# A change to a kernel

A Trainium2 kernel in Tile for eight cores. Each change is traced through the code before it is run; then its result is given, and at the end why.

## The inputs

From the reference program:

~~~python
D_MODEL = 1024
BATCH = 1
SEQ = 256
DEPTH = 2
D_MIX = D_MODEL
HG_HEADS = 4
HG_WIDTH = D_MIX // 4
HG_HEAD_DIM = HG_WIDTH // HG_HEADS
HG_KEY_DIM = 64
HG_CHUNK = 16
LRU_WIDTH = D_MIX // 4
LRU_BLOCKS = 4
LRU_BLOCK_DIM = LRU_WIDTH // LRU_BLOCKS
CONV_WIDTH = 4
LRU_C = 8.0
DA_WIDTH = D_MIX - HG_WIDTH - LRU_WIDTH
DA_HEADS = 4
DA_HEAD_DIM = DA_WIDTH // (2 * DA_HEADS)
Q_BLOCK = 128
D_FF = 3584
N_EXPERTS = 8
TOP_K = 2
N_DENSE = (DEPTH + 1) // 2
N_MOE = DEPTH // 2
DN_ALPHA = (2.0 * DEPTH) ** 0.25
DN_BETA = (8.0 * DEPTH) ** -0.25
EPS = 1e-5
PROJ_SIZES = (HG_HEADS * HG_KEY_DIM, HG_HEADS * HG_KEY_DIM, HG_WIDTH, HG_WIDTH,
              LRU_WIDTH, LRU_WIDTH, DA_WIDTH, DA_WIDTH, DA_WIDTH)
PROJ_SPLITS = tuple(sum(PROJ_SIZES[:i + 1]) for i in range(len(PROJ_SIZES) - 1))
D_PROJ = sum(PROJ_SIZES)
kernel_name = 'hybrid_hgrn2_rglru_diffattn_moe_deepnorm'
~~~

The reference program's inputs, by name, type and shape, before any split over the cores:

~~~text
x: bfloat16 [1, 256, 1024]
w_in: bfloat16 [2, 1024, 3072]
w_out: bfloat16 [2, 1024, 1024]
hg_lb_logits: bfloat16 [2, 256]
hg_norm_g: bfloat16 [2, 256]
lru_conv_w: bfloat16 [2, 4, 256]
lru_conv_b: bfloat16 [2, 256]
lru_wa: bfloat16 [2, 4, 64, 64]
lru_ba: bfloat16 [2, 256]
lru_wx: bfloat16 [2, 4, 64, 64]
lru_bx: bfloat16 [2, 256]
lru_lambda: bfloat16 [2, 256]
da_lq1: bfloat16 [2, 64]
da_lk1: bfloat16 [2, 64]
da_lq2: bfloat16 [2, 64]
da_lk2: bfloat16 [2, 64]
da_norm_g: bfloat16 [2, 512]
ln1_g: bfloat16 [2, 1024]
ln1_b: bfloat16 [2, 1024]
ln2_g: bfloat16 [2, 1024]
ln2_b: bfloat16 [2, 1024]
ffn_wg: bfloat16 [1, 1024, 3584]
ffn_wu: bfloat16 [1, 1024, 3584]
ffn_wd: bfloat16 [1, 3584, 1024]
router_w: bfloat16 [1, 1024, 8]
moe_wg: bfloat16 [1, 8, 1024, 3584]
moe_wu: bfloat16 [1, 8, 1024, 3584]
moe_wd: bfloat16 [1, 8, 3584, 1024]
~~~

## The kernel

This version passes the check below. Parts that the changes do not touch are left out, as marked.

~~~python
import math
import ml_dtypes
import numpy as np
import concourse.bass as bass
from concourse import mybir
from concourse.dve_ops import TENSOR_MUL_SAT
BF = mybir.dt.bfloat16
F32 = mybir.dt.float32
ACT = mybir.ActivationFunctionType
ALU = mybir.AluOpType
AX = mybir.AxisListType
GROUPS = [list(range(8))]
ALPHA = float((2.0 * 2) ** 0.25)
EPS = 1e-5
EMAX = 2.0 ** 60
H4 = ("core_b", "hbm")
ALL8 = ("core_a", "core_b", "hbm")
def input_shard_spec():
    return {
# ... lines 20 to 29 left out
        "ffn_wg": (None, None, ALL8),
        "ffn_wu": (None, None, ALL8),
        "ffn_wd": (None, ALL8, None),
# ... lines 33 to 36 left out
def _level_tables():
    u = np.arange(128)
    mats, masks = [], []
    for L in (64, 32, 16, 8, 4, 2, 1):
        A = np.zeros((128, 128), np.float32)
        M = np.zeros((128, 128), np.float32)
        for t in range(128):
            blk = t // (2 * L) * 2 * L
            mid = blk + L
            if t >= mid:
                A[mid:t + 1, t] = 1.0
                M[blk:mid, t] = 1.0
            else:
                A[t + 1:mid, t] = 1.0
        mats.append(A)
        masks.append(M)
    pre_q = (u[:, None] <= u[None, :]).astype(np.float32)
    pre_k = (u[:, None] > u[None, :]).astype(np.float32)
    return mats, masks, pre_q, pre_k
def _const_tables():
    bf = ml_dtypes.bfloat16
    mats, masks, pre_q, pre_k = _level_tables()
    ident = np.eye(128, dtype=np.float32)
    upper = (np.arange(128)[:, None] < np.arange(128)[None, :]).astype(np.float32)
    iota = np.broadcast_to(np.arange(256, dtype=np.float32) - 256.0, (128, 256))
    q = np.arange(128)[:, None]
# ... lines 63 to 69 stand in the diff
    out = outs[0]
    V, S, G, T = nc.vector, nc.scalar, nc.gpsimd, nc.tensor
    keep_np, mix_np = _const_tables()
    keep_d = nc.inline_tensor(keep_np, name="tbl_keep")
    mix_d = nc.inline_tensor(mix_np, name="tbl_mix")
    S.preload_act_table_set("natural_log_exp_and_others")
    pid = nc.partition_id()
    hh = pid % 4
    role = pid // 4
    rh = (pid // 4) * (pid % 4)
    ET = mybir.EngineType
# ... lines 81 to 83 left out
    with st:
        cst = st.enter_context(tc.sbuf_pool(name="cst", bufs=1))
        moew = st.enter_context(tc.sbuf_pool(name="moew", bufs=1))
        wts = st.enter_context(tc.sbuf_pool(name="wts", bufs=1))
# ... lines 88 to 90 left out
        def ps(shape, dtype=F32, name="ps"):
            return psum_box[0].tile(shape, dtype, tag="ps", name=name)
        BLK = 14336
        OFF_FG, OFF_FU, OFF_FD, OFF_WO, OFF_WI, OFF_TBL = 0, 7168, 14336, 22528, 30720, 43008
        dmas = []
        def load(dst, src, lag=None):
            d = nc.sync.dma_start(out=dst, in_=src)
            if lag and len(dmas) >= lag:
                tc.add_manual_dep(d.ins, dmas[-lag].ins.name, SYNC, reason="bounded queue")
            dmas.append(d)
            return d
        def w_in_tile(l):
            return wts.tile([128, 8, 704], BF, name=f"w_in{l}", offset=OFF_WI)
# ... lines 104 to 121 stand in the diff
            load(w[:, 0, :], src[bass.ds(64 * hh + 512 * role + 64 * rh, 128), :], lag)
            load(w[:, 1, :], src[bass.ds(64 * hh + 256, 128), :], lag)
            return w
        xin = moew.tile([128, 2, 1024], BF, name="xin", offset=7 * BLK)
        com = cst.tile([128, 768], BF, name="com")
# ... lines 127 to 140 stand in the diff
        iota = com[:, 256:512]
# ... lines 142 to 148 stand in the diff
        onesb = cst.tile([128, 128], BF, name="onesb")
        zerob = cst.tile([128, 128], BF, name="zerob")
        onesf = cst.tile([128, 128], F32, name="onesf")
        epsc = cst.tile([128, 1], F32, name="epsc")
        rows = moew.tile([128, 128], BF, name="rows", offset=6 * BLK)
        rowl = moew.tile([128, 128], BF, name="rowl", offset=6 * BLK + 512)
        V.memset(rows[:], 0.0)
        V.memset(rowl[:], 0.0)
        V.memset(ones64[:], 1.0 / 64)
        V.memset(ones128[:], 1.0 / 128)
        V.memset(ones1k[:], 1.0 / 1024)
        V.memset(onesb[:], 1.0)
# ... lines 161 to 166 stand in the diff
        lbl = moew.tile([128, 2, 64], BF, name="lbl", offset=6 * BLK + 256)
        rw = cst.tile([128, 8, 8], BF, name="rw")
        q, q2 = nc.gpsimd, nc.scalar
        q.dma_start(out=rows[32:40, 0:64], in_=ins["lru_conv_w"][:, :, :].rearrange("l j c -> (l j) c"))
        q.dma_start(out=rows[40:42, 0:64], in_=ins["lru_conv_b"][:, :])
        q2.dma_start(out=rows[0:2, 0:64], in_=ins["lru_ba"][:, :])
        q2.dma_start(out=rows[0:2, 64:128], in_=ins["lru_bx"][:, :])
        q2.dma_start(out=rows[2:4, 0:64], in_=ins["lru_lambda"][:, :])
        q.dma_start(out=rows[42:44, 0:64], in_=ins["hg_lb_logits"][:, :])
        q.dma_start(out=gwt[0:64, :, 0:64], in_=ins["lru_wa"][:, 0].rearrange("l i j -> i l j"))
        q.dma_start(out=gwt[64:128, :, 64:128], in_=ins["lru_wx"][:, 0].rearrange("l i j -> i l j"))
        q2.dma_start(out=rows[4:6, :], in_=ins["da_norm_g"][:, :])
        q2.dma_start(out=rows[6:8, 0:64], in_=ins["hg_norm_g"][:, :])
        for i, n in enumerate(("da_lq1", "da_lk1", "da_lq2", "da_lk2")):
            q.dma_start(out=rows[8 + 2 * i:10 + 2 * i, 0:64], in_=ins[n][:, :])
        for i, n in enumerate(("ln1_g", "ln1_b", "ln2_g", "ln2_b")):
            q.dma_start(out=rowl[16 * i:16 * i + 16, :], in_=ins[n][:, :].rearrange("l (t c) -> (l t) c", c=128))
        q.dma_start(out=lbl[:], in_=ins["hg_lb_logits"][:, :].unsqueeze(0).broadcast_to([128, 2, 64]))
        q.dma_start(out=rw[:], in_=ins["router_w"][0].rearrange("(k p) e -> p k e", p=128))
        ag = act.tile([128, 8, 256], BF, name="ag")
        agv = ag[:].rearrange("p s (k t) -> p s k t", k=8)
        x2 = act.tile([128, 2, 8, 128], BF, name="x2")
        psum_cm = tc.psum_pool(name="psA", bufs=8)
        psum_box[0] = psum_cm.__enter__()
        def warm(n):
            pw_ = ps([128, 256], name="warm")
            for _ in range(n):
# ... lines 194 to 200 stand in the diff
                for j in range(4):
                    kt = g * 4 + j
                    T.transpose(pt[:, j, :], xin[:, h, kt * 128:(kt + 1) * 128], ident)
                if g == 0:
                    V.tensor_copy(x2[:, h, 0:4, :], pt[:])
                else:
                    S.copy(x2[:, h, 4:8, :], pt[:])
        def split():
            V.tensor_copy(x2[:, 0].rearrange("p k (s t) -> p k s t", s=4), agv[:, 0:4].rearrange("p s k t -> p k s t"))
            d1, s1 = x2[:, 1].rearrange("p k (s t) -> p k s t", s=4), agv[:, 4:8].rearrange("p s k t -> p k s t")
            S.copy(d1[:, 0:4], s1[:, 0:4])
# ... lines 212 to 219 stand in the diff
        tl = cst.tile([128, 8], F32, name="tl")
        lb = cst.tile([128, 64], F32, name="lb")
        lp = cst.tile([128, 4], F32, name="lp")
        wdiag = [cst.tile([128, 4, 128], BF, name=f"wdiag{l}") for l in range(2)]
        def col(i, p0=0, p1=128):
            return cols[p0:p1, i:i + 1]
# ... lines 226 to 278 stand in the diff
        def load_block(kind, e):
            b = place[kind, e]
            pool, off = (moew, BLK * b) if b < 8 else (wts, BLK * (b - 8))
            if kind == "d":
                t_ = pool.tile([128, 7, 1024], BF, name=f"m{kind}{e}", offset=off)
                src = ins["moe_wd"][0, e].rearrange("(c p) d -> p c d", p=128)
            else:
                t_ = pool.tile([128, 8, 896], BF, name=f"m{kind}{e}", offset=off)
                src = ins["moe_wg" if kind == "g" else "moe_wu"][0, e].rearrange("(k p) f -> p k f", p=128)
            mw[kind, e] = t_
            for c in range(t_.shape[1]):
                load(t_[:, c, :], src[:, c, :], LAG)
        def exchange(dst, src, **how):
            with tc.collective(replica_groups=GROUPS, shared_outs=[dst], sems=1) as cc:
                (r,) = cc.sems
                inc = cc.remote_dma_broadcast_einops(dst, src, remote_sem=r, **how)
                cc.wait_inc(r, inc, acquire=[dst])
        def a2a(dst, src):
            exchange(dst[:], src[:], rearrange="R p S c -> S p R c")
        def allgather(dst8, src):
            exchange(dst8, src, repeat="R p c -> S p R c")
# ... lines 300 to 304 left out
        def pack(send, quarter, src, eng):
            dst = send[:].rearrange("p s (k t) -> p k s t", k=8)[:, 2 * quarter:2 * quarter + 2, :, :]
            s_ = src.rearrange("p k (s t) -> p k s t", s=8)
            if eng == 0:
                V.tensor_copy(dst, s_)
            else:
                S.copy(dst, s_)
        def mixer(l, pool, send):
            W = w_in[l]
            f_ = [pool.tile([128, 256], F32, name=f"f{i}") for i in range(7)]
            b_ = [pool.tile([128, n], BF, name=f"b{i}") for i, n in enumerate((1024, 1024, 1024, 256, 264, 256, 256, 128, 512))]
            OT = pool.tile([128, 256], BF, name="OT")
            mx = pool.tile([128, 8], F32, name="mx")
            M = act.tile([128, 8, 256], BF, tag="recv", name="scr")[:].rearrange("p a b -> p (a b)")
# ... lines 319 to 323 left out
            else:
                def mv(k):
                    return agv[:, :, k, :]
                def ov(ap):
                    return ap.rearrange("p (a t) -> p a t", a=8)
            def proj(name, c0, n):
                p_ = ps([n, 256], name=name)
                for k in range(8):
                    T.matmul(ov(p_[:]), W[:, k, c0:c0 + n], mv(k), start=(k == 0), stop=(k == 7))
                return p_
            def tokens(name, cols_of):
                p_ = ps([128, 2, 128], name=name)
                for h in range(2):
                    for k in range(8):
                        rhs = cols_of(k)
                        o_ = p_[:, h, :] if len(rhs.shape) == 2 else p_[:, h, :].rearrange("p (a c) -> p a c", a=2)
                        T.matmul(o_, x2[:, h, k, :], rhs, start=(k == 0), stop=(k == 7))
                return p_
            def project_out(parts):
                for g in range(4):
                    p_ = ps([128, 2, 256], name="pwo")
                    for j in range(2):
                        d = (2 * g + j) * 128
                        for n, (w, o) in enumerate(parts):
                            T.matmul(p_[:, j, :], w[:, d:d + 128], o, start=(n == 0), stop=(n == len(parts) - 1))
                    pack(send, g, p_[:], g % 2)
# ... lines 350 to 358 stand in the diff
                V.tensor_scalar(e1v[:, 0], e1v[:, 0], EMAX, None, ALU.min)
                pf = proj("pf", 0, 128)
                if l == 0:
                    S.activation(nl, e1v[:, 0], ACT.Ln, bias=1.0)
                else:
                    V.tensor_tensor(e1v[:, 1], e1v[:, 0], lb[:].unsqueeze(1).broadcast_to([128, 2, 64]), ALU.mult)
                    S.activation(e1[:], e1[:], ACT.Ln, bias=1.0)
                    V.tensor_tensor(nl, e1v[:, 0], e1v[:, 1], ALU.subtract)
# ... lines 367 to 463 stand in the diff
                    T.matmul(sc[c][:, 0:128], ident, maskz[:, 128:256], start=True, stop=False)
                    T.matmul(sc[c][:, 0:128], qk[r0:r1, 0:128], qk[r0:r1, 256:384], start=False, stop=True)
                    T.matmul(sc[c][:, 128:384], ident, maskz, start=True, stop=False)
                    T.matmul(sc[c][:, 128:384], qk[r0:r1, 128:256], qk[r0:r1, 256:512], start=False, stop=True)
# ... lines 468 to 476 stand in the diff
                                     bias=mx[:, 2 * c + b:2 * c + b + 1], accum_out=mx[:, 4 + 2 * c + b:5 + 2 * c + b])
                for c in range(2):
# ... lines 479 to 530 stand in the diff
            a2a(recv, send)
            warm(22)
            pr = ps([128, 256], name="pr")
            for r in range(8):
                T.matmul(pr[:], ident, recv[:, r, :], start=(r == 0), stop=(r == 7))
            y = act.tile([128, 256], F32, tag="y", bufs=2, name="y")
            V.scalar_tensor_tensor(y[:], xo[:], ALPHA, pr[:], ALU.mult, ALU.add)
            yb = act.tile([128, 8, 2, 32], BF, tag="yb", name="yb")
            y3 = y[:].rearrange("p (k t) -> p k t", k=8)
            S.activation(yb[:, :, 1, :], y3, ACT.Square)
            V.tensor_copy(yb[:, :, 0, :], y3)
            pst = ps([128, 64], name="pst")
            for k in range(8):
                T.matmul(pst[:], ones1k[:], yb[:, k, :, :].rearrange("p a t -> p (a t)"), start=(k == 0), stop=(k == 7))
            if not last:
                warm(30)
            m2 = act.tile([128, 32], F32, tag="m2", bufs=2, name="m2")
            S.activation(m2[:], pst[:, 0:32], ACT.Square)
            V.tensor_tensor(m2[:], pst[:, 32:64], m2[:], ALU.subtract)
            V.tensor_scalar(m2[:], m2[:], 0.0, None, ALU.max)
            V.tensor_tensor(y3, y3, pst[:, 0:32].unsqueeze(1).broadcast_to([128, 8, 32]), ALU.subtract)
            S.activation(m2[:], m2[:], ACT.Ln, bias=epsc[:])
            prs = ps([128, 32], name="prs")
            S.activation(prs[:], m2[:], ACT.Exp, scale=-0.5)
            gi = 32 * (n - 1) + 8 * l
            bi = gi + 16
            gb = lnc[:, gi:gi + 8].unsqueeze(2).broadcast_to([128, 8, 32])
            bb = lnc[:, bi:bi + 8].unsqueeze(2).broadcast_to([128, 8, 32])
            V.tensor_tensor(y3, y3, gb, ALU.mult)
            V.tensor_tensor(y3, y3, prs[:].unsqueeze(1).broadcast_to([128, 8, 32]), ALU.mult)
            xn = act.tile([128, 256], BF, tag="xn", bufs=2, name="xn")
            V.tensor_tensor(xn[:].rearrange("p (k t) -> p k t", k=8), y3, bb, ALU.add)
            if not last:
# ... lines 564 to 588 stand in the diff
        load_ffn()
        send = new_send()
        with tc.sbuf_pool(name="mx0", bufs=1) as pool:
            mixer(0, pool, send)
        w_in[1] = w_in_tile(1)
        w_in_load(w_in[1], 1, "ABCDE", LAG)
        w_out.append(w_out_load(1, LAG))
        load_block("g", 0)
        load_block("u", 0)
        late_params()
        xn, xo = reduce_ln(send, 1, 0, xo)
        S.preload_act_table_set("silu_and_others")
        allgather(ag[:], xn[:])
        w_in_dup(w_in[1], G)
        for kind, e in (("g", 1), ("u", 1), ("d", 0)):
            load_block(kind, e)
        send = new_send()
# ... lines 606 to 613 left out
        send = new_send()
# ... lines 615 to 622 left out
        with tc.sbuf_pool(name="moe", bufs=1) as pool, tc.psum_pool(name="psAcc", bufs=1) as psacc:
            plg = ps([128, 2, 8], name="plg")
            for h in range(2):
                for k in range(8):
                    T.matmul(plg[:, h, :], x2[:, h, k, :], rw[:, k, :], start=(k == 0), stop=(k == 7))
            xt = act.tile([128, 2, 1024], BF, tag="recv", name="xt")
            m8 = pool.tile([128, 2, 8], F32, name="m8")
            for h in range(2):
                V.max(m8[:, h, :], plg[:, h, :])
            mine = plg[:, :, bass.ds(role * 4, 4)]
            selb = pool.tile([128, 2, 4], BF, name="selb")
            V.tensor_tensor(selb[:], mine, m8[:, :, 1:2].broadcast_to([128, 2, 4]), ALU.is_ge)
            lo = pool.tile([128, 2, 5], F32, name="lo")
            V.tensor_tensor(lo[:, :, 0:4], mine, m8[:, :, 0:1].broadcast_to([128, 2, 4]), ALU.subtract)
            V.tensor_tensor(lo[:, :, 4:5], m8[:, :, 1:2], m8[:, :, 0:1], ALU.subtract)
            S.activation(lo[:], lo[:], ACT.Exp)
            S.preload_act_table_set("silu_and_others")
            ptx = []
            for h in range(2):
                ptx.append(ps([128, 1024], BF, name="ptx"))
                for k in range(8):
                    T.transpose(ptx[h][:, 128 * k:128 * k + 128], x2[:, h, k, :], ident)
                if h == 0:
                    ppos = ps([128, 3, 4], name="ppos")
# ... lines 647 to 654 left out
            V.scalar_tensor_tensor(pos[:], selb[:], -256.0, ppos[:, 0:2, :], ALU.mult, ALU.add)
            V.tensor_copy(xt[:, 0, :], ptx[0][:])
            S.copy(xt[:, 1, :], ptx[1][:])
            rT, rS, rV = {}, {}, {}
            def load_count(eng, out_, e, pats):
                r_ = eng.value_load(cnt[0:1, e:e + 1], min_val=1, max_val=256)
                regs_ = [eng.shape_register(len(pats) * e + i) for i in range(len(pats))]
                eng.move_shape(regs_, [[f(r_) for f in pat] for _, pat in pats])
                for (key, _), s_ in zip(pats, regs_):
                    out_[key, e] = s_
# ... lines 665 to 682 left out
            for g in range(4):
                T.matmul(acc[g][:].rearrange("p a t -> p (a t)"), zerob[:], com[:, 0:512], start=True, stop=False)
            count(0)
            cw = pool.tile([128, 2, 1], F32, name="cw")
            V.tensor_scalar(cw[:], lo[:, :, 4:5], 1.0, None, ALU.add)
            V.reciprocal(cw[:], cw[:])
            V.tensor_tensor(lo[:, :, 0:4], lo[:, :, 0:4], cw[:].broadcast_to([128, 2, 4]), ALU.mult)
            cwb = pool.tile([128, 2, 4, 2], BF, name="cwb")
            V.tensor_copy(cwb[:, :, :, 0], lo[:, :, 0:4])
            V.tensor_tensor(cwb[:, :, :, 1], lo[:, :, 0:4], cwb[:, :, :, 0], ALU.subtract)
# ... lines 693 to 696 left out
            xgs = [act.tile([128, 8, 256], BF, tag="send", name="xgA"), wts.tile([128, 8, 256], BF, name="xgB", offset=OFF_TBL)]
            hm = [pool.tile([128, 7, 256], BF, name=f"hm{i}") for i in range(2)]
            def gather(e):
                P = Ps[e]
                xg = xgs[e % 2]
                for g in range(4):
                    pgx = ps([128, 2, 256], name="pgx")
# ... lines 704 to 708 left out
                    dst = xg[:, 2 * g:2 * g + 2, :]
                    if g % 2:
                        V.tensor_copy(shp(dst, rV["pair", e]), shp(pgx[:], rV["pair", e]))
                    else:
                        S.activation(shp(dst, rS["pair", e]), shp(pgx[:], rS["pair", e]), ACT.Copy)
# ... lines 714 to 716 left out
                ppt = ps([128, 2, 256], BF, name="ppt")
                pcw = ps([128, 2, 2], name="pcw")
                for s_ in range(2):
                    for h in range(2):
                        T.transpose(ppt[:, s_, 128 * h:128 * h + 128], P[:, h, 128 * s_:128 * s_ + 128], ident)
                for s_ in range(2):
                    for h in range(2):
                        T.matmul(pcw[:, s_, :], P[:, h, 128 * s_:128 * s_ + 128], cwb[:, h, e, :], start=(h == 0), stop=(h == 1))
                V.tensor_copy(PT[:, e], ppt[:])
                V.reduce_sum(cws[:, e, :], pcw[:], axis=AX.X)
            def up_gate(e):
                wg_, wu_, xg, h_ = mw["g", e], mw["u", e], xgs[e % 2], hm[e % 2]
# ... lines 729 to 747 left out
            def down(e):
                w_, h_ = mw["d", e], hm[e % 2]
                for g in range(4):
                    p_ = ps([128, 2, 256], name="pdn")
# ... lines 752 to 755 left out
                    dst = yT[:, 2 * g:2 * g + 2, :]
# ... lines 757 to 760 left out
            def slots(e):
# ... lines 762 to 769 left out
                for g in range(2):
# ... lines 771 to 773 left out
                    dst = ysl[:, 1, 512 * g:512 * g + 512].rearrange("p (j t) -> p j t", j=4)
# ... lines 775 to 821 left out
~~~

## The check

Each version is built for the chip and then run in the instruction-level simulator with its race detector on. The run must end, and the outputs must be finite and agree with the reference within bounds. A version can fail by a data race, a semaphore race, a deadlock, NaN or inf, wrong values, a read of memory that it has not written, or a refusal by the build. The simulator fills memory that was never written with NaN and refuses most reads of bytes that still belong to an earlier tile. Tile gives a tile its slot at its first write; tiles of one tag take their slots in the order in which the code first writes them, while other ready work may be reordered; a deadlock over slots is found when the kernel is built.

## Change 1, to the kernel above

~~~diff
--- before.py
+++ after.py
@@ -63,7 +63,7 @@
     k = np.arange(128)[None, :]
     causal = np.where(k <= q, 0.0, -1e30)
     keep = np.concatenate([ident, upper, iota, np.zeros((128, 128)), causal], axis=1)
-    mix = np.concatenate(mats[:4] + [pre_k] + mats[4:] + [pre_q] + masks, axis=1)
+    mix = np.concatenate(mats[:4] + [pre_k] + mats[4:] + [pre_q] + masks[3:], axis=1)
     return keep.astype(bf), mix.astype(bf)
 def kernel(tc, ins, outs):
     nc = tc.nc
@@ -104,18 +104,18 @@
         def w_in_load(w, l, which, lag=None):
             src = ins["w_in"][l].rearrange("(k p) c -> p k c", p=128)
             plan = {
-                "A": (64, 256 + 64 * hh + 2304 * role + 64 * rh, 128),
-                "B": (192, 512 + 64 * hh + 1536 * role + 64 * rh, 128),
-                "C": (384, 64 * hh + 1536 * role + 64 * rh, 128),
+                "A": (64, 256 + 64 * hh + 1792 * role + 64 * rh, 128),
+                "B": (192, 512 + 64 * hh + 1024 * role + 64 * rh, 128),
+                "C": (384, 64 * hh + 2560 * role + 64 * rh, 128),
                 "D": (576, 768 + 64 * hh + 256 * role, 64),
                 "E": (640, 1280 + 64 * hh, 64),
             }
             for c in which:
                 dst, off, n = plan[c]
                 load(w[:, :, dst:dst + n], src[:, :, bass.ds(off, n)], lag)
-        def w_in_dup(w, eng):
-            for (dst, frm) in ((0, 64), (512, 576), (320, 384)):
-                eng.tensor_copy(w[:, :, dst:dst + 64], w[:, :, frm:frm + 64])
+        def w_in_dup(w, eng, dsts=(0, 512, 320)):
+            for dst in dsts:
+                eng.tensor_copy(w[:, :, dst:dst + 64], w[:, :, dst + 64:dst + 128])
         def w_out_load(l, lag=None):
             w = wts.tile([128, 2, 1024], BF, name=f"w_out{l}", offset=OFF_WO + 4096 * l)
             src = ins["w_out"][l]
@@ -127,14 +127,14 @@
         S.dma_start(out=com[:, 0:128], in_=keep_d[:, 0:128])
         load(xin[:, 0, :], ins["x"][0, 0:128, :])
         load(xin[:, 1, :], ins["x"][0, 128:256, :])
-        mixt = wts.tile([128, 2048], BF, name="mixt", offset=OFF_TBL)
+        mixt = wts.tile([128, 1664], BF, name="mixt", offset=OFF_TBL)
         w_in = [w_in_tile(0), None]
         w_in_load(w_in[0], 0, "AB")
         w_in_load(w_in[0], 0, "DC")
         load(mixt[:, 0:1152], mix_d[:, 0:1152])
         w_in_load(w_in[0], 0, "E")
         load(com[:, 128:768], keep_d[:, 128:768])
-        load(mixt[:, 1152:2048], mix_d[:, 1152:2048])
+        load(mixt[:, 1152:1664], mix_d[:, 1152:1664])
         w_out = [w_out_load(0)]
         ident = com[:, 0:128]
         upper = com[:, 128:256]
@@ -142,7 +142,7 @@
         maskz = com[:, 512:768]
         a_low = mixt[:, 0:512]
         a_up = [mixt[:, 512:1024], mixt[:, 640:1152]]
-        masks = mixt[:, 1152:2048]
+        masks = mixt[:, 1152:1664]
         ones64 = cst.tile([64, 64], BF, name="ones64")
         ones128 = cst.tile([128, 128], BF, name="ones128")
         ones1k = cst.tile([128, 128], BF, name="ones1k")
@@ -161,6 +161,8 @@
         V.memset(zerob[:], 0.0)
         V.memset(onesf[:], 1.0)
         V.memset(epsc[:], EPS)
+        lnq = cst.tile([128, 1], F32, name="lnq")
+        V.memset(lnq[:], math.log(0.25))
         gwt = cst.tile([128, 2, 128], BF, name="gwt")
         V.memset(gwt[:], 0.0)
         gates_w = [gwt[:, l, :] for l in range(2)]
@@ -194,7 +196,7 @@
                 T.matmul(pw_[:], onesb[:], filler[:], start=True, stop=True)
         filler = cst.tile([128, 256], BF, name="filler")
         V.memset(filler[:], 0.0)
-        warm(12)
+        warm(7)
         for h in range(2):
             for g in range(2):
                 pt = ps([128, 4, 128], BF, name="xT")
@@ -212,8 +214,7 @@
             V.tensor_copy(d1[:, 4:8], s1[:, 4:8])
         xo = act.tile([128, 256], F32, name="xo")
         V.tensor_copy(xo[:].rearrange("p (a k t) -> p a k t", a=1, k=8), x2[:, bass.ds(role, 1), :, bass.ds(hh * 32, 32)])
-        warm(24)
-        w_in_dup(w_in[0], V)
+        warm(12)
         cols = cst.tile([128, 48], F32, name="cols")
         lnc = cst.tile([128, 64], F32, name="lnc")
         prm = cst.tile([128, 16], F32, name="prm")
@@ -226,53 +227,59 @@
         def conv_diag(l):
             for j in range(4):
                 V.tensor_scalar(wdiag[l][:, j, :], ident, col(32 + 4 * l + j), None, ALU.mult)
-        def params():
+        def param_cols():
             V.tensor_copy(rows[32:44, 64:128], rows[32:44, 0:64])
             prow = ps([128, 128], BF, name="prow")
             T.transpose(prow[:], rows[:], ident)
             V.tensor_copy(cols[:], prow[:, 0:48])
+        def params():
+            param_cols()
+            conv_diag(0)
+            V.tensor_scalar(prm[:, 0:2], cols[:, 0:2], 0.5, None, ALU.mult)
             V.tensor_tensor(lp[:, 0:2], cols[:, 8:10], cols[:, 10:12], ALU.mult)
             V.tensor_tensor(lp[:, 2:4], cols[:, 12:14], cols[:, 14:16], ALU.mult)
-            V.tensor_tensor(tl[:, 2:3], cols[:, 43:44], cols[:, 42:43], ALU.subtract)
-            V.tensor_scalar(tl[:, 0:2], cols[:, 2:4], -1.0, None, ALU.mult)
             plam = ps([128, 4], name="plam")
             T.matmul(plam[:], onesf[:], lp[:], start=True, stop=True)
-            conv_diag(0)
-            V.tensor_scalar(prm[:, 0:2], cols[:, 0:2], -1.0, None, ALU.mult)
-            S.activation(tl[:, 0:3], tl[:, 0:3], ACT.Exp)
+            S.activation(tl[:, 0:2], cols[:, 2:4], ACT.Exp, scale=-1.0)
             S.activation(tl[:, 4:8], plam[:], ACT.Exp)
-            V.tensor_scalar(tl[:, 0:3], tl[:, 0:3], EMAX, None, ALU.min)
-            S.activation(tl[:, 0:3], tl[:, 0:3], ACT.Ln, bias=1.0)
+            V.tensor_scalar(tl[:, 0:2], tl[:, 0:2], EMAX, None, ALU.min)
+            S.activation(tl[:, 0:2], tl[:, 0:2], ACT.Ln, bias=1.0)
+        def params_rest():
             for l in range(2):
                 li = 0.8 - 0.6 * math.exp(-0.3 * l)
                 V.tensor_tensor(prm[:, 8 + l:9 + l], tl[:, 6 + l:7 + l], tl[:, 4 + l:5 + l], ALU.subtract)
                 V.tensor_scalar(prm[:, 8 + l:9 + l], prm[:, 8 + l:9 + l], -li, None, ALU.add)
                 V.tensor_scalar(prm[:, 10 + l:11 + l], cols[:, 4 + l:5 + l], 1.0 - li, None, ALU.mult)
-            V.tensor_scalar(prm[:, 2:4], tl[:, 0:2], -8.0, None, ALU.mult)
-            V.tensor_scalar(prm[:, 4:6], tl[:, 0:2], -16.0, None, ALU.mult)
-            V.tensor_scalar(prm[:, 6:7], tl[:, 2:3], -1.0, None, ALU.mult)
+            V.tensor_scalar(prm[:, 2:4], tl[:, 0:2], -4.0, None, ALU.mult)
+            V.tensor_scalar(prm[:, 4:6], tl[:, 0:2], -8.0, None, ALU.mult)
         def late_params():
+            V.tensor_tensor(tl[:, 2:3], cols[:, 43:44], cols[:, 42:43], ALU.subtract)
+            V.tensor_tensor(lb[:], lbl[:, 0, :], lbl[:, 1, :], ALU.subtract)
+            S.activation(tl[:, 2:3], tl[:, 2:3], ACT.Exp)
+            S.activation(lb[:], lb[:], ACT.Exp)
+            V.tensor_scalar(tl[:, 2:3], tl[:, 2:3], EMAX, None, ALU.min)
             conv_diag(1)
-            V.tensor_tensor(lb[:], lbl[:, 0, :], lbl[:, 1, :], ALU.subtract)
-            S.activation(lb[:], lb[:], ACT.Exp)
+            S.activation(tl[:, 2:3], tl[:, 2:3], ACT.Ln, bias=1.0)
             V.tensor_scalar(lb[:], lb[:], 1.0, EMAX, ALU.add, ALU.min)
             V.reciprocal(lb[:], lb[:])
             prow = ps([128, 128], BF, name="prow")
             T.transpose(prow[:], rowl[:], ident)
             V.tensor_copy(lnc[:], prow[:, 0:64])
-        params()
+            V.tensor_scalar(prm[:, 6:7], tl[:, 2:3], -1.0, None, ALU.mult)
         LAG = 3
-        fwg = wts.tile([128, 8, 448], BF, name="fwg", offset=OFF_FG)
-        fwu = wts.tile([128, 8, 448], BF, name="fwu", offset=OFF_FU)
-        fwd = wts.tile([112, 4, 1024], BF, name="fwd", offset=OFF_FD)
+        fgu = wts.tile([128, 8, 2, 448], BF, name="fgu", offset=OFF_FG)
+        fgh = cst.tile([128, 8, 2, 64], BF, name="fgh")
+        fwd = wts.tile([128, 4, 1024], BF, name="fwd", offset=OFF_FD)
         def load_ffn():
-            for t_, n in ((fwg, "ffn_wg"), (fwu, "ffn_wu")):
+            for i, n in enumerate(("ffn_wg", "ffn_wu")):
                 src = ins[n][0].rearrange("(k p) f -> p k f", p=128)
                 for k2 in range(4):
-                    load(t_[:, 2 * k2:2 * k2 + 2, :], src[:, 2 * k2:2 * k2 + 2, :], LAG)
-            src = ins["ffn_wd"][0].rearrange("(c p) d -> p c d", p=112)
-            for c in range(4):
-                load(fwd[:, c, :], src[:, c, :], LAG)
+                    load(fgu[:, 2 * k2:2 * k2 + 2, i, :], src[:, 2 * k2:2 * k2 + 2, :], LAG)
+                G.tensor_copy(fgh[:, :, i, :], fgu[:, :, i, 0:64])
+            src = ins["ffn_wd"][0]
+            load(fwd[64:128, 3, :], src[0:64, :], LAG)
+            for c in range(3):
+                load(fwd[:, c, :], src[64 + 128 * c:192 + 128 * c, :], LAG)
         place = {("g", 0): 0, ("u", 0): 1, ("g", 1): 2, ("u", 1): 3, ("d", 0): 4, ("g", 2): 5, ("u", 2): 6, ("d", 1): 7,
                  ("g", 3): 8, ("u", 3): 9, ("d", 2): 10, ("d", 3): 0}
         mw = {}
@@ -350,9 +357,11 @@
             with tc.If(pid < 4) as arm:
                 ek, e1, eq, eg, gt, rs = (f_[i] for i in range(6))
                 E, QE, KE = ([b_[i][:, 512 * b:512 * b + 512].rearrange("p (s t) -> p s t", s=4) for b in range(2)] for i in range(3))
-                kk, nv, qq, sq, slb = b_[3], b_[4], b_[5], b_[6], b_[8]
+                kk, nv, qq, sq = b_[3], b_[4], b_[5], b_[6]
                 nl = nv[:, 0:128].rearrange("p (h c) -> p h c", h=2)
                 vi = nv[:, 128:256].rearrange("p (h c) -> p h c", h=2)
+                if l == 0:
+                    w_in_dup(W, V, (0,))
                 ptm = tokens("ptm", lambda k: W[:, k, 64:320].rearrange("p (a c) -> p a c", a=2)[:, :, 0:64])
                 e1v = e1[:].rearrange("p (a h c) -> p a h c", a=2, h=2)
                 S.activation(e1v[:, 0], ptm[:, :, 0:64], ACT.Exp, scale=-1.0)
@@ -367,97 +376,112 @@
                 V.tensor_copy(vi, ptm[:, :, 64:128])
                 S.activation(ek[:], pf[:], ACT.Exp)
                 V.tensor_scalar(ek[:], ek[:], EMAX, None, ALU.min)
-                pq = proj("pq", 320, 128)
+                if l == 0:
+                    w_in_dup(W, V, (320,))
+                else:
+                    pg = proj("pg", 576, 64)
                 pD = []
                 for b in range(2):
                     p_ = ps([128, 512], name="pD")
                     T.matmul(p_[0:64, :], nl[:, b, :], a_low, start=True, stop=True)
                     T.matmul(p_[64:128, :], nl[:, b, :], a_up[b], start=True, stop=True)
                     pD.append(p_)
-                pg = proj("pg", 576, 64)
-                warm(10)
+                pq = proj("pq", 320, 128)
+                if l == 0:
+                    pg = proj("pg", 576, 64)
+                    param_cols()
+                cmb = ps([128, 3, 128], name="cmb")
+                T.matmul(cmb[:].rearrange("p a t -> p (a t)"), zerob[:], com[:, 0:384], start=True, stop=False)
+                warm(8)
                 S.activation(ek[:], ek[:], ACT.Ln, bias=1.0)
-                S.activation(eq[:], pq[:], ACT.Exp, scale=-1.0)
-                V.tensor_scalar(eq[:], eq[:], EMAX, None, ALU.min)
                 if l == 0:
                     S.activation(kk[:], ek[:], ACT.Exp, scale=-1.0)
                 else:
                     S.activation(kk[:], ek[:], ACT.Exp, scale=-1.0, bias=prm[:, 6:7])
                 S.activation(E[0], pD[0][:].rearrange("p (s t) -> p s t", s=4), ACT.Exp, scale=-1.0)
+                S.activation(eq[:], pq[:], ACT.Exp, scale=-1.0)
+                V.tensor_scalar(eq[:], eq[:], EMAX, None, ALU.min)
+                V.tensor_tensor(KE[0], kk[:, 0:128].unsqueeze(1).broadcast_to([128, 4, 128]), E[0], ALU.mult)
+                S.activation(E[1], pD[1][:].rearrange("p (s t) -> p s t", s=4), ACT.Exp, scale=-1.0)
                 S.activation(eq[:], eq[:], ACT.Ln, bias=1.0)
                 S.activation(eq[:], eq[:], ACT.Exp, scale=-1.0)
-                V.tensor_tensor(KE[0], kk[:, 0:128].unsqueeze(1).broadcast_to([128, 4, 128]), E[0], ALU.mult)
+                V.tensor_tensor(KE[1], kk[:, 128:256].unsqueeze(1).broadcast_to([128, 4, 128]), E[1], ALU.mult)
                 V.tensor_tensor(qq[:], pq[:], eq[:], ALU.mult)
-                S.activation(E[1], pD[1][:].rearrange("p (s t) -> p s t", s=4), ACT.Exp, scale=-1.0)
                 V.tensor_tensor(QE[0], qq[:, 0:128].unsqueeze(1).broadcast_to([128, 4, 128]), E[0], ALU.mult)
                 S.activation(eg[0:64, :], pg[:], ACT.Exp, scale=-1.0)
+                V.tensor_tensor(QE[1], qq[:, 128:256].unsqueeze(1).broadcast_to([128, 4, 128]), E[1], ALU.mult)
                 V.tensor_scalar(eg[0:64, :], eg[0:64, :], EMAX, None, ALU.min)
-                V.tensor_tensor(KE[1], kk[:, 128:256].unsqueeze(1).broadcast_to([128, 4, 128]), E[1], ALU.mult)
-                V.tensor_tensor(QE[1], qq[:, 128:256].unsqueeze(1).broadcast_to([128, 4, 128]), E[1], ALU.mult)
-                lo, up, dg = [], [], ps([128, 2, 128], name="sdg")
+                S.activation(eg[0:64, :], eg[0:64, :], ACT.Ln, bias=1.0)
+                S.activation(eg[0:64, :], eg[0:64, :], ACT.Exp, scale=-1.0)
+                lv, dg = [], ps([128, 2, 128], name="sdg")
                 for b in range(2):
-                    s_ = ps([128, 4, 128], name="slo")
-                    for j in range(4):
-                        T.matmul(s_[:, j, :], KE[b][0:64, j, :], QE[b][0:64, j, :], start=True, stop=True)
-                    lo.append(s_)
-                    T.matmul(dg[:, b, :], kk[0:64, 128 * b:128 * b + 128], qq[0:64, 128 * b:128 * b + 128], start=True, stop=True)
-                    s_ = ps([128, 4, 128], name="sup")
+                    s_ = ps([128, 4, 128], name="slv")
+                    T.matmul(s_[:, 0, :], KE[b][0:64, 3, :], QE[b][0:64, 3, :], start=True, stop=True)
                     for j in range(3):
                         i = j + 1 - b
-                        T.matmul(s_[:, j, :], KE[b][64:128, i, :], QE[b][64:128, i, :], start=True, stop=True)
+                        T.matmul(s_[:, j + 1, :], KE[b][64:128, i, :], QE[b][64:128, i, :], start=True, stop=True)
+                    lv.append(s_)
+                    T.matmul(dg[:, b, :], kk[0:64, 128 * b:128 * b + 128], qq[0:64, 128 * b:128 * b + 128], start=True, stop=True)
+                    for j, L in enumerate((64, 32, 16)):
+                        for u in range(0, 128, 2 * L):
+                            T.matmul(cmb[u:u + L, b, u + L:u + 2 * L], KE[b][0:64, j, u:u + L], QE[b][0:64, j, u + L:u + 2 * L],
+                                     start=False, stop=False)
                     if b == 1:
-                        T.matmul(s_[:, 3, :], KE[0][64:128, 0, :], QE[1][64:128, 3, :], start=True, stop=True)
-                    up.append(s_)
-                mk = masks.rearrange("p (s t) -> p s t", s=7)
-                Mb = [M[:, 0:896].rearrange("p (s t) -> p s t", s=7), M[:, 896:1792].rearrange("p (s t) -> p s t", s=7)]
-                Md = M[:, 1792:2048].rearrange("p (s t) -> p s t", s=2)
-                Mp = b_[7]
-                S.activation(eg[0:64, :], eg[0:64, :], ACT.Ln, bias=1.0)
-                S.activation(eg[0:64, :], eg[0:64, :], ACT.Exp, scale=-1.0)
-                V.tensor_tensor(Mb[0][:, 0:4, :], lo[0][:], mk[:, 0:4, :], ALU.mult)
-                S.copy(slb[:], lo[1][:].rearrange("p s t -> p (s t)"))
-                V.tensor_tensor(Mb[0][:, 4:7, :], up[0][:, 0:3, :], mk[:, 4:7, :], ALU.mult)
-                S.copy(Mp[:], up[1][:, 3, :])
+                        T.matmul(cmb[:, 2, :], KE[0][64:128, 0, :], QE[1][64:128, 3, :], start=False, stop=True)
+                mk = masks.rearrange("p (s t) -> p s t", s=4)
+                Mb = [M[:, 512 * b:512 * b + 512].rearrange("p (s t) -> p s t", s=4) for b in range(2)]
+                Mc = M[:, 1024:1408].rearrange("p (s t) -> p s t", s=3)
+                Md = M[:, 1408:1664].rearrange("p (s t) -> p s t", s=2)
+                V.tensor_tensor(Mb[0], lv[0][:], mk, ALU.mult)
+                V.tensor_tensor(Mb[1], lv[1][:], mk, ALU.mult)
+                S.copy(Mc, cmb[:])
                 V.tensor_tensor(Md, dg[:], ident.unsqueeze(1).broadcast_to([128, 2, 128]), ALU.mult)
-                V.tensor_tensor(Mb[1][:, 4:7, :], up[1][:, 0:3, :], mk[:, 4:7, :], ALU.mult)
-                V.tensor_tensor(Mb[1][:, 0:4, :], slb[:].rearrange("p (s t) -> p s t", s=4), mk[:, 0:4, :], ALU.mult)
                 V.scalar_tensor_tensor(gt[0:64, :], pg[:], col(6 + l, 0, 64), eg[0:64, :], ALU.mult, ALU.mult)
                 po = ps([64, 2, 128], name="po")
+                parts = [[(vi[:, b, :], Mb[b][:, j, :]) for j in range(4)] for b in range(2)]
+                parts[1] += [(vi[:, 0, :], Mc[:, 2, :])]
                 for b in range(2):
-                    mid = [(vi[:, b, :], Mb[b][:, j, :]) for j in range(7)]
-                    seq = mid + [(vi[:, b, :], Md[:, b, :])]
-                    if b == 1:
-                        seq = [(vi[:, 0, :], Mp[:]), (vi[:, 1, :], Md[:, 1, :])] + mid[4:] + mid[:4]
-                    for n, (v_, m_) in enumerate(seq):
-                        T.matmul(po[:, b, :], v_, m_, start=(n == 0), stop=(n == len(seq) - 1))
+                    parts[b] += [(vi[:, b, :], Mc[:, b, :]), (vi[:, b, :], Md[:, b, :])]
+                    for n, (v_, m_) in enumerate(parts[b]):
+                        T.matmul(po[:, b, :], v_, m_, start=(n == 0), stop=(n == len(parts[b]) - 1))
                 pof = po[:].rearrange("p b t -> p (b t)")
                 S.activation(sq[0:64, :], pof, ACT.Square)
                 pm = ps([64, 256], name="pm")
                 T.matmul(pm[:], ones64[:], sq[0:64, :], start=True, stop=True)
-                warm(10)
+                warm(7)
                 V.tensor_tensor(gt[0:64, :], pof, gt[0:64, :], ALU.mult)
                 S.activation(rs[0:64, :], pm[:], ACT.Ln, bias=epsc[0:64, :])
                 S.activation(rs[0:64, :], rs[0:64, :], ACT.Exp, scale=-0.5)
                 V.tensor_tensor(OT[0:64, :], rs[0:64, :], gt[0:64, :], ALU.mult)
                 project_out([(w_out[l][0:64, 0, :], OT[0:64, :])])
             with arm.Else():
+                if l == 1:
+                    S.preload_act_table_set("exp_and_others")
                 sg, aa, uu, ix, hs, gl, rd = f_
                 pp, wt, vt, xp, xc, sd = b_[0], b_[2], b_[3], b_[4], b_[5], b_[6]
                 qk, dgl = b_[1][:, 0:512], b_[1][:, 512:1024].rearrange("p (j t) -> p j t", j=4)
                 OL = b_[2][:, 512:768]
                 V.memset(OL[64:128, :], 0.0)
+                if l == 0:
+                    w_in_dup(W, V, (512,))
+                V.memset(xp[:, 0:4], 0.0)
+                pk = proj("pk", 64, 128)
+                S.copy(qk[:, 256:512], pk[:])
+                pq = proj("pq", 192, 128)
+                V.tensor_copy(qk[:, 0:256], pq[:])
                 pl = proj("pl", 512, 128)
-                V.memset(xp[:, 0:4], 0.0)
                 V.tensor_copy(xp[:, 4:260], pl[:])
-                pk = proj("pk", 192, 128)
-                S.copy(qk[:, 256:512], pk[:])
-                pq = proj("pq", 384, 128)
-                V.tensor_copy(qk[:, 0:256], pq[:])
+                if l == 0:
+                    params()
+                    S.preload_act_table_set("exp_and_others")
+                plg = proj("plg", 640, 64)
+                S.activation(gl[0:64, :], plg[:], ACT.Square)
                 pc = ps([128, 256], name="pc")
                 for j in range(4):
                     T.matmul(pc[:], wdiag[l][:, j, :], xp[:, j + 1:j + 257], start=(j == 0), stop=(j == 3))
                 S.activation(xc[:], pc[:], ACT.Identity, bias=col(40 + l))
-                plg = proj("plg", 640, 64)
+                V.tensor_scalar(gl[0:64, :], gl[0:64, :], 0.044715, 1.0, ALU.mult, ALU.add)
+                V.tensor_tensor(gl[0:64, :], plg[:], gl[0:64, :], ALU.mult)
                 sc = [ps([128, 384], name=f"sc{c}") for c in range(2)]
                 for c in range(2):
                     r0, r1 = 64 * c, 64 * c + 64
@@ -468,9 +492,10 @@
                     if c == 0:
                         pgt = ps([128, 256], name="pgt")
                         T.matmul(pgt[:], gates_w[l], xc[:], start=True, stop=True)
-                S.activation(sg[:], pgt[:], ACT.Exp, scale=-1.0, bias=prm[:, l:l + 1])
-                pv = tokens("pv", lambda k: W[:, k, 64:192])
-                warm(8)
+                S.activation(sg[:], pgt[:], ACT.Tanh, scale=0.5, bias=prm[:, l:l + 1])
+                S.activation(gl[0:64, :], gl[0:64, :], ACT.Tanh, scale=math.sqrt(2.0 / math.pi))
+                pv = tokens("pv", lambda k: W[:, k, 384:512])
+                warm(6)
                 def softmax(c):
                     for b, (a0, a1) in enumerate(((0, 128), (128, 384))):
                         S.activation(pp[:, 384 * c + a0:384 * c + a1], sc[c][:, a0:a1], ACT.Exp, scale=0.125,
@@ -479,52 +504,43 @@
                     V.reduce_max(mx[:, 2 * c:2 * c + 1], sc[c][:, 0:128], axis=AX.X)
                     V.reduce_max(mx[:, 2 * c + 1:2 * c + 2], sc[c][:, 128:384], axis=AX.X)
                     V.tensor_scalar(mx[:, 2 * c:2 * c + 2], mx[:, 2 * c:2 * c + 2], -0.125, None, ALU.mult)
-                    if c == 0:
-                        V.tensor_scalar(sg[:], sg[:], EMAX, None, ALU.min)
-                        S.activation(sg[:], sg[:], ACT.Ln, bias=1.0)
-                        S.activation(sg[:], sg[:], ACT.Exp, scale=-1.0)
-                softmax(0)
-                S.activation(aa[0:64, :], sg[0:64, :], ACT.Exp, scale=prm[0:64, 2 + l:3 + l])
-                S.activation(uu[0:64, :], sg[0:64, :], ACT.Exp, scale=prm[0:64, 4 + l:5 + l])
-                softmax(1)
+                    softmax(c)
+                if l == 0:
+                    params_rest()
+                S.activation(aa[0:64, :], sg[0:64, :], ACT.Exp, scale=prm[0:64, 2 + l:3 + l], bias=prm[0:64, 2 + l:3 + l])
+                S.activation(uu[0:64, :], sg[0:64, :], ACT.Exp, scale=prm[0:64, 4 + l:5 + l], bias=prm[0:64, 4 + l:5 + l])
+                S.preload_act_table_set("natural_log_exp_and_others")
                 V.tensor_copy(vt[:], pv[:].rearrange("p h c -> p (h c)"))
-                V.tensor_scalar(uu[0:64, :], uu[0:64, :], 1.0, -1e-18, ALU.subtract, ALU.min)
-                V.tensor_tensor(ix[0:64, :], sg[64:128, :], xc[64:128, :], ALU.mult)
-                S.activation(uu[0:64, :], uu[0:64, :], ACT.Ln, scale=-1.0)
-                S.activation(uu[0:64, :], uu[0:64, :], ACT.Exp, scale=0.5)
-                S.activation(gl[0:64, :], plg[:], ACT.Square)
                 V.reciprocal(mx[:, 4:8], mx[:, 4:8])
                 for b in range(2):
                     V.tensor_scalar(dgl[:, b, :], ident, mx[:, 4 + b:5 + b], None, ALU.mult)
                     V.tensor_scalar(dgl[:, 2 + b, :], ident, mx[:, 6 + b:7 + b], prm[:, 8 + l:9 + l], ALU.mult, ALU.mult)
+                V.tensor_scalar(uu[0:64, :], uu[0:64, :], 1.0, -1e-18, ALU.subtract, ALU.min)
+                S.activation(uu[0:64, :], uu[0:64, :], ACT.Ln, scale=-1.0)
+                S.activation(uu[0:64, :], uu[0:64, :], ACT.Exp, scale=0.5, bias=lnq[0:64, :])
                 pw = ps([128, 3, 128], name="pw")
                 for j, b in enumerate((0, 1, 1)):
                     for c in range(2):
                         T.matmul(pw[:, j, :], pp[:, 384 * c + 128 * j:384 * c + 128 * j + 128], dgl[:, 2 * c + b, :],
                                  start=(c == 0), stop=(c == 1))
-                V.tensor_tensor(uu[0:64, :], uu[0:64, :], ix[0:64, :], ALU.mult)
+                V.scalar_tensor_tensor(ix[0:64, :], sg[64:128, :], 1.0, xc[64:128, :], ALU.add, ALU.mult)
                 V.tensor_copy(wt[:, 0:384], pw[:].rearrange("p j t -> p (j t)"))
                 po = ps([128, 2, 128], name="po")
                 T.matmul(po[:, 0, :], vt[:, 0:128], wt[:, 0:128], start=True, stop=True)
                 T.matmul(po[:, 1, :], vt[:, 0:128], wt[:, 128:256], start=True, stop=False)
                 T.matmul(po[:, 1, :], vt[:, 128:256], wt[:, 256:384], start=False, stop=True)
                 pof = po[:].rearrange("p b t -> p (b t)")
-                V.tensor_scalar(gl[0:64, :], gl[0:64, :], 0.044715, 1.0, ALU.mult, ALU.add)
-                V.tensor_tensor(gl[0:64, :], plg[:], gl[0:64, :], ALU.mult)
+                V.scalar_tensor_tensor(gl[0:64, :], gl[0:64, :], 1.0, plg[:], ALU.add, ALU.mult)
+                V.tensor_tensor(uu[0:64, :], uu[0:64, :], ix[0:64, :], ALU.mult)
                 S.activation(sd[:], pof, ACT.Square)
-                S.activation(gl[0:64, :], gl[0:64, :], ACT.Exp, scale=-2.0 * math.sqrt(2.0 / math.pi))
                 pm = ps([128, 256], name="pm")
                 T.matmul(pm[:], ones128[:], sd[:], start=True, stop=True)
                 warm(12)
                 V.tensor_tensor_scan(hs[0:64, :], aa[0:64, :], uu[0:64, :], 0.0, ALU.mult, ALU.add)
                 S.activation(rd[:], pm[:], ACT.Ln, bias=epsc[:])
                 S.activation(rd[:], rd[:], ACT.Exp, scale=-0.5)
-                V.tensor_scalar(gl[0:64, :], gl[0:64, :], EMAX, None, ALU.min)
-                S.activation(gl[0:64, :], gl[0:64, :], ACT.Ln, bias=1.0)
-                S.activation(gl[0:64, :], gl[0:64, :], ACT.Exp, scale=-1.0)
-                V.tensor_tensor(hs[0:64, :], plg[:], hs[0:64, :], ALU.mult)
+                V.tensor_tensor(OL[0:64, :], hs[0:64, :], gl[0:64, :], ALU.mult)
                 V.scalar_tensor_tensor(OT[:], pof, prm[:, 10 + l:11 + l], rd[:], ALU.mult, ALU.mult)
-                V.tensor_tensor(OL[0:64, :], hs[0:64, :], gl[0:64, :], ALU.mult)
                 project_out([(w_out[l][:, 0, :], OT[:]), (w_out[l][:, 1, :], OL)])
         def reduce_ln(send, n, l, xo, last=False):
             recv = act.tile([128, 8, 256], BF, tag="recv", name="recv")
@@ -564,25 +580,29 @@
                 V.tensor_tensor(y3, y3, bb, ALU.add)
             return xn, y
         def ffn(pool, send):
-            hs = []
-            for c in range(4):
-                gu = ps([112, 2, 256], name="gu")
-                for i, w in enumerate((fwg, fwu)):
-                    for k in range(8):
-                        T.matmul(gu[:, i, :].rearrange("p (s t) -> p s t", s=8), w[:, k, 112 * c:112 * c + 112],
-                                 agv[:, :, k, :], start=(k == 0), stop=(k == 7))
-                e = pool.tile([112, 256], F32, name=f"fe{c}")
-                S.activation(e[:], gu[:, 0, :], ACT.Silu)
-                h_ = pool.tile([112, 256], BF, name=f"fh{c}")
-                V.tensor_tensor(h_[:], gu[:, 1, :], e[:], ALU.mult)
-                hs.append(h_)
+            def tile7(out_, w):
+                for k in range(8):
+                    T.matmul(out_.rearrange("p (s t) -> p s t", s=8), w(k), agv[:, :, k, :], start=(k == 0), stop=(k == 7))
+            h_ = [pool.tile([128, 256], BF, name=f"fh{c}") for c in range(4)]
+            e = [pool.tile([128, 256], F32, name=f"fe{c}") for c in range(4)]
+            gu = ps([128, 256], name="gu")
+            tile7(gu[:], lambda k: fgh[:, k].rearrange("p a c -> p (a c)"))
+            S.activation(e[3][64:128, :], gu[0:64, :], ACT.Silu)
+            V.tensor_tensor(h_[3][64:128, :], gu[64:128, :], e[3][64:128, :], ALU.mult)
+            for c in range(3):
+                gu = ps([128, 2, 256], name="gu")
+                for i in range(2):
+                    tile7(gu[:, i, :], lambda k: fgu[:, k, i, 64 + 128 * c:192 + 128 * c])
+                S.activation(e[c][:], gu[:, 0, :], ACT.Silu)
+                V.tensor_tensor(h_[c][:], gu[:, 1, :], e[c][:], ALU.mult)
             S.preload_act_table_set("natural_log_exp_and_others")
             for g in range(4):
                 pdn = ps([128, 2, 256], name="pdn")
                 for j in range(2):
                     d = (2 * g + j) * 128
-                    for c in range(4):
-                        T.matmul(pdn[:, j, :], fwd[:, c, d:d + 128], hs[c][:], start=(c == 0), stop=(c == 3))
+                    T.matmul(pdn[:, j, :], fwd[64:128, 3, d:d + 128], h_[3][64:128, :], start=True, stop=False)
+                    for c in range(3):
+                        T.matmul(pdn[:, j, :], fwd[:, c, d:d + 128], h_[c][:], start=False, stop=(c == 2))
                 pack(send, g, pdn[:], g % 2)
         def new_send():
             return act.tile([128, 8, 256], BF, tag="send", name="send")
~~~

### Trace

1. The hunks, in diff order.
- `_const_tables`: `masks` becomes `masks[3:]`, so `mixt` shrinks from 2048 to 1664 columns, with its load and the `masks` view.
- `w_in_load`: offsets of A, B, C change for role 1. `w_in_dup` takes a destination list.
- New `lnq` in `cst`; warm counts change; the early dup is removed.
- `params` is split into `param_cols`, `params`, `params_rest`, `late_params`; its call moves into the arms.
- `fwg`/`fwu` become `fgu`, plus `fgh` in `cst`; `fwd` is 128 partitions.
- HGRN arm: new PSUM tile `cmb`; `slv` replaces `slo`/`sup`; `Mc` replaces `slb` and `Mp`.
- LRU/attention arm: tanh gates, other weight columns, table preloads.
- `ffn`: 64+3×128 split.

2. Table columns. `mats[:4]` is 512, `pre_k` 128, `mats[4:]` 384, `pre_q` 128: 1152. Four masks (levels 8, 4, 2, 1) add 512, giving 1664. Both loads, `[0:1152]` and `[1152:1664]`, cover it. In `a_low`, slots 0..3 are levels 64, 32, 16, 8. `a_up[0]` is pre_k, 4, 2, 1; `a_up[1]` is 4, 2, 1, pre_q.

3. Weight offsets. The projection starts are q 0, f 256, i 512, g 768, lru x 1024, lru gate 1280, da q 1536, da k 2048, da v 2560. Role 1 has rh = hh. A is 256+1792+128hh = 2048+128hh (k); B is 512+1024+128hh = 1536+128hh (q); C is 2560+128hh (v). The arm reads `pk` at 64 (A), `pq` at 192 (B), `pv` at 384:512 (C). The largest end is C: 192+2560+192+128 = 3072 = D_PROJ, in range. Role 0 is unchanged.

4. Does each arm have its duplicate columns at l = 0? HGRN reads 0:128 (`pf`), 320:448 (`pq`) and 576:640. `w_in_dup(W, V, (0,))` and `(320,)` stand before those reads. The other arm reads 512:640 after `(512,)`. Destination 320:384 lies after B's end at 320, and 512:576 after C's end at 512. For l = 1 the call on G fills all three.

5. Parameters. `cols` is written by `param_cols()` in the HGRN arm and by `params()` in the Else arm, so each core has it before `late_params`. HGRN cores read `col(6 + l)` and `prm[:, 6:7]`, the latter from `late_params`. `prm[:, 0:6]`, `8:12` and `wdiag[0]` are read only in Else, where `params` and `params_rest` write them, both layers at l = 0. `wdiag[1]` comes from `late_params` on all cores. A tile first written inside the arms and read afterwards already occurs with `send`. `rows` and `rowl` are read before the load of u2 into block 6.

6. PSUM slots, tag "ps", 8. HGRN at l = 0: ptm, pf, pD0, pD1, pq, pg, prow, cmb fill all eight; the ninth (warm) takes ptm's slot once `vi` is copied. sdg and the two slv reuse pf, prow, pD, whose readers need no later PSUM tile. `po` follows the reads of pq and of lv. In Else, `plg` lives until `gl` is finished; with sc0, sc1, pgt, pv that is five of the eight. No cycle of slots appears.

7. `cmb` accumulation. The fill `zerob` × `com[:, 0:384]`, start=True, writes zero on 128 partitions × 384 columns (all of com there is finite) and sets every bit. Level 64 writes partitions 0:64, columns 64:128. Level 32, u=0: 0:32, columns 32:64; u=64: 64:96, columns 96:128. Level 16, u=96: partitions 96:112, columns 112:128. The targets are disjoint, start at 0/32/64/96, and add onto zero. The keys [blk, mid) and queries [mid, blk+2L) equal the dropped masks. No later start=True goes to this bank. The stop flag appears only on the last matmul; the Trainium skill's PSUM page says `last_mm` has no effect.

8. Score tiles. `s_[:, 0]` is level 8 (slot 3); `s_[:, j+1]` uses i = j+1-b: b=0 gives 1, 2, 3 and b=1 gives 0, 1, 2, levels 4, 2, 1 both times, in mask order. `cmb[:, 2]` pairs pre_k with pre_q. `parts[1]` uses it with `vi[:, 0]`. `M` views end at 1664 of 2048.

9. Do two row tiles meet in one bank? `s_[:, 0]` takes K rows 0:64, the next matmul `s_[:, 1]` takes rows 64:128, same bank. Likewise level 16 at b=1 (rows 0:64) is followed by `cmb[:, 2]` (rows 64:128). The earlier code kept rows 0:64 in `slo` and 64:128 in `sup`. The Trainium skill's PSUM page states that simultaneous writes of different row tiles into one bank and quadrant collide, and that software must prevent it. No line orders the two beyond the TensorE queue. This is a true hazard on silicon. Whether the race detector separates two in-order TensorE writes is not settled by any printed line, so it remains a possible B.

10. LRU algebra. sg = tanh((z+b)/2), with `prm[:, 0:2]` at 0.5·bias. The gate is (sg+1)/2, so -8·tl·gate = -4·tl·(sg+1): scale and bias both -4·tl, and -8·tl for the square. `uu` gets bias ln 0.25, hence a quarter of the root; `ix` is twice the gated input; `gl` is twice the GELU. 0.25·2·2 = 1, as the scan is linear in `uu`. `lnq` is memset at the start. `ix` inputs are both on 64:128, the same quadrant.

11. Activation tables. The arm runs Ln in `params`, then preloads `exp_and_others`; Square, Identity, Tanh, Exp follow. `natural_log_exp_and_others` is preloaded before `uu`'s Ln. The Trainium skill's ScalarE page lists tanh with exp. At l = 1 the preload is at the arm's head.

12. FFN. `fgu` is 8·2·448·2 = 14336 bytes from 0, ending at OFF_FD. `fgh` holds 64 gate and 64 up columns; `gu[0:64]` is gate, `gu[64:128]` up. Silu writes `e[3][64:128]`, and the product reads 64:128 on both inputs. `fwd[64:128, 3]` holds rows 0:64, matching `h_[3][64:128]`; `fwd[:, c]` holds rows 64+128c to 192+128c, ending at 448. In `pdn` a K=64 matmul is followed by K=128, which share row groups. Unwritten `h_[3][0:64]` is never read. The Pool copies touch SBUF only.

13. Unused `b_[7]` and `b_[8]` are no longer written or read, so they do no harm to data.

14. Weighing. Values, columns, slots and lifetimes close. The riskiest new accesses are the two row tiles sharing a bank in `slv` and `cmb`; values there close by step 7's fill and disjoint targets, while timing rests on the TensorE queue alone. The forecast is a pass, with B as the main alternative.

Verdict before the run: it passes the check (chance of passing: 66 in 100).

### Result

The version failed with a data race.

~~~text
concourse.bass_interp.WorkerRaceCondition: Worker process crashed during simulation: 1 (exit code 1), 2 (exit code 1), 3 (exit code 1), 4 (exit code 1)
Worker 1 raised bass_rust.PsumBankConflict: PSUM bank conflict (core 0): PE WRITE(slv_372) and the earlier PE WRITE(slv_372) both use PSUM bank 3, partitions 0-31, and nothing orders them: the earlier instruction is PE instruction #180 and engine PE is only synchronized with PE instructions through #160. PSUM collision: two Tensor Engine matmuls from different row tiles (stationary operands at SBUF partitions 0 and 64, tiling mode 64x128) write the same PSUM bank quadrant (partitions 0-127 and 0-127) without ordering. The PE array runs different row tiles of one tiling mode concurrently; on tr [cut]
Prior Instruction I-373 :  PE Matmult wait:S[DVE_88]>=52 out=[dt.float32@slv_372_set:[[512, 128], [1, 128]]] in=[dt.bfloat16@b1_269_set+384:[[1024, 64], [1, 128]], dt.bfloat16@b2_270_set+384:[[1024, 64], [1, 128]]] start_tensor_calc=True stop_tensor_calc=True tile_size=(64, 128) tile_position=(0, 0) ldweights=False  layer=timed_kernel
Current Instruction I-374 :  PE Matmult out=[dt.float32@slv_372_set+128:[[512, 128], [1, 128]]] in=[dt.bfloat16@b1_269_set+65664:[[1024, 64], [1, 128]], dt.bfloat16@b2_270_set+65664:[[1024, 64], [1, 128]]] start_tensor_calc=True stop_tensor_calc=True tile_size=(64, 128) tile_position=(64, 0) ldweights=False  layer=timed_kernel
Prior Instruction Traceback:
File "kernel.py", line 612, in kernel
mixer(0, pool, send)
File "kernel.py", line 419, in mixer
T.matmul(s_[:, 0, :], KE[b][0:64, 3, :], QE[b][0:64, 3, :], start=True, stop=True)
~~~

## Trying a fix

Step 9 found it: I-373 (tile position (0, 0)) and I-374 ((64, 0)) both write `slv_372`, bank 3, with PE synchronized only through #160 before #180. `cmb` repeats the slip. Here each row tile gets its own bank; `sdg` and slot 0 of `slv` have room.

~~~diff
--- before.py
+++ after.py
@@ -391,6 +391,6 @@
                     pg = proj("pg", 576, 64)
                     param_cols()
-                cmb = ps([128, 3, 128], name="cmb")
-                T.matmul(cmb[:].rearrange("p a t -> p (a t)"), zerob[:], com[:, 0:384], start=True, stop=False)
+                cmb = ps([128, 2, 128], name="cmb")
+                T.matmul(cmb[:].rearrange("p a t -> p (a t)"), zerob[:], com[:, 0:256], start=True, stop=False)
                 warm(8)
                 S.activation(ek[:], ek[:], ACT.Ln, bias=1.0)
@@ -414,8 +414,8 @@
                 S.activation(eg[0:64, :], eg[0:64, :], ACT.Ln, bias=1.0)
                 S.activation(eg[0:64, :], eg[0:64, :], ACT.Exp, scale=-1.0)
-                lv, dg = [], ps([128, 2, 128], name="sdg")
+                lv, dg = [], ps([128, 4, 128], name="sdg")
                 for b in range(2):
                     s_ = ps([128, 4, 128], name="slv")
-                    T.matmul(s_[:, 0, :], KE[b][0:64, 3, :], QE[b][0:64, 3, :], start=True, stop=True)
+                    T.matmul(dg[:, 2 + b, :], KE[b][0:64, 3, :], QE[b][0:64, 3, :], start=True, stop=True)
                     for j in range(3):
                         i = j + 1 - b
@@ -428,13 +428,16 @@
                                      start=False, stop=False)
                     if b == 1:
-                        T.matmul(cmb[:, 2, :], KE[0][64:128, 0, :], QE[1][64:128, 3, :], start=False, stop=True)
+                        T.matmul(s_[:, 0, :], KE[0][64:128, 0, :], QE[1][64:128, 3, :], start=True, stop=True)
+                        T.matmul(cmb[:].rearrange("p a t -> p (a t)"), zerob[:], com[:, 0:256], start=False, stop=True)
                 mk = masks.rearrange("p (s t) -> p s t", s=4)
                 Mb = [M[:, 512 * b:512 * b + 512].rearrange("p (s t) -> p s t", s=4) for b in range(2)]
                 Mc = M[:, 1024:1408].rearrange("p (s t) -> p s t", s=3)
                 Md = M[:, 1408:1664].rearrange("p (s t) -> p s t", s=2)
-                V.tensor_tensor(Mb[0], lv[0][:], mk, ALU.mult)
-                V.tensor_tensor(Mb[1], lv[1][:], mk, ALU.mult)
-                S.copy(Mc, cmb[:])
-                V.tensor_tensor(Md, dg[:], ident.unsqueeze(1).broadcast_to([128, 2, 128]), ALU.mult)
+                for b in range(2):
+                    V.tensor_tensor(Mb[b][:, 0, :], dg[:, 2 + b, :], mk[:, 0, :], ALU.mult)
+                    V.tensor_tensor(Mb[b][:, 1:4, :], lv[b][:, 1:4, :], mk[:, 1:4, :], ALU.mult)
+                S.copy(Mc[:, 0:2, :], cmb[:])
+                S.copy(Mc[:, 2, :], lv[1][:, 0, :])
+                V.tensor_tensor(Md, dg[:, 0:2, :], ident.unsqueeze(1).broadcast_to([128, 2, 128]), ALU.mult)
                 V.scalar_tensor_tensor(gt[0:64, :], pg[:], col(6 + l, 0, 64), eg[0:64, :], ALU.mult, ALU.mult)
                 po = ps([64, 2, 128], name="po")
~~~

`sdg` and `cmb` now receive 64-row matmuls only from rows 0:64, and each `slv` only from rows 64:128. `sdg` grows to exactly one 2 KiB bank, so the tile count stays. Every slot read is written, `lv[0]` slot 0 is never read, and the closing matmul adds zero over all of `cmb`. The remaining risk is a second fault in the column-tiled `cmb` writes, the `pdn` mix of 64 and 128 rows, or the tanh arm. Chance of passing: 80 in 100.

The patched version passed the check.

The pass confirms that the patch cures the fault: rows 0:64 write `sdg` and `cmb`, rows 64:128 write `slv`, with no added wait. "`cmb` repeats the slip" is not shown: its pair writes 16 and 128 partitions, and no run places both in one tiling mode. That hunk and the closing matmul were not tested alone; the patched version was not run on a chip. The price is two vector multiplies, one copy and one matmul more; no further place shows.

## Why change 1 failed

The message and the PSUM page cited in step 9 give the rule: different row tiles of one tiling mode run concurrently and may not write one bank and quadrant unordered. Before the change, `slo` and `sdg` held rows 0:64 and `sup` rows 64:128. A chip is at risk too: that page measures error 1004 for such pairs at four or more fp32 columns per matmul; these write 128.

The trace in hindsight. Step 9 found the exact pair and the rule, then left it open with "Whether the race detector separates two in-order TensorE writes is not settled by any printed line". Step 14 then forecast a pass although it wrote that "timing rests on the TensorE queue alone". The page that step 9 cited asks for software synchronization, so queue order could not be assumed to be enough.

Step 9's second pair, in `cmb`, is not tested by either run. Its level-16 matmul writes 16 partitions and the pre_k/pre_q matmul writes 128, and no printed line shows that the two run in one tiling mode, as the message's rule requires. The patched version does not have the pair.

Step 7's closing on the fill and disjoint targets settles values only, since the message's pair also writes disjoint columns. Step 6 names reuse of particular slots without showing the release order. Its conclusion that there is no cycle of slots agrees with the run, which got past the build, where such a deadlock is found; the particular slots are not tested. Step 12 notes that `pdn` mixes K=64 and K=128 and rightly raises no fault from it: those share row groups, and the patched version keeps them and passes.

To carry over. When matmuls are regrouped into shared PSUM tiles, list each one's operand start partition, K and output partitions: row tiles of one tiling mode, such as those starting at 0 and 64 here, that write one quadrant need separate banks, or a wait or an explicit drain between them, even when their columns are disjoint and they stand in order on TensorE.
